# A change to a kernel

A Trainium2 kernel in raw Bass. Each change is traced through the code before it is run; then its result is given, and at the end why.

## The inputs

From the reference program:

~~~python
D_MODEL = 1024
BATCH = 1
SEQ = 256
DEPTH = 4
DEC_BATCH = 8
DEC_SEQ = 8
PAST_LEN = 2048
PAGE_SIZE = 128
F32 = jnp.float32
N_MIXERS = 3
N_A = (DEPTH + 2) // N_MIXERS
N_B = (DEPTH + 1) // N_MIXERS
N_C = DEPTH // N_MIXERS
EXPAND = 2
BRANCH = EXPAND * D_MODEL
CONV_W = 4
EPS = 1e-6
LRU_WIDTH = BRANCH
LRU_BLOCKS = 8
LRU_BLOCK = LRU_WIDTH // LRU_BLOCKS
LRU_C = 8.0
SSD_HEAD_DIM = 64
SSD_HEADS = BRANCH // SSD_HEAD_DIM
SSD_STATE = 128
SSD_GROUPS = 8
SSD_CONV_DIM = BRANCH + 2 * SSD_GROUPS * SSD_STATE
SSD_CHUNK = 128
HGRN_KEY_DIM = 128
HGRN_HEADS = BRANCH // HGRN_KEY_DIM
HGRN_VAL_DIM = BRANCH // HGRN_HEADS
HGRN_CHUNK = 16
N_MEM = 256
X_HEADS = 4
X_HEAD_DIM = D_MODEL // X_HEADS
kernel_name = 'hybrid_rglru_ssd_hgrn2_memxattn_step'
~~~

The reference program's inputs, by name, type and shape:

~~~text
x_prompt: float32 [1, 256, 1024]
x_sample: float32 [8, 8, 1024]
mem_prompt: float32 [1, 256, 1024]
state_rglru_conv: float32 [2, 8, 3, 2048]
state_rglru_h: float32 [2, 8, 2048]
state_ssd_conv: float32 [1, 8, 3, 4096]
state_ssd: float32 [1, 8, 32, 64, 128]
state_hgrn: float32 [1, 8, 16, 128, 128]
cache_mem_k: float32 [4, 8, 256, 4, 256]
cache_mem_v: float32 [4, 8, 256, 4, 256]
norm_g: float32 [4, 4, 1024]
mem_norm_g: float32 [4, 1024]
rg_w_in: float32 [2, 1024, 4096]
rg_conv_w: float32 [2, 4, 2048]
rg_conv_b: float32 [2, 2048]
rg_w_a: float32 [2, 8, 256, 256]
rg_b_a: float32 [2, 2048]
rg_w_x: float32 [2, 8, 256, 256]
rg_b_x: float32 [2, 2048]
rg_lambda: float32 [2, 2048]
rg_w_out: float32 [2, 2048, 1024]
ssd_w_in: float32 [1, 1024, 6176]
ssd_conv_w: float32 [1, 4, 4096]
ssd_conv_b: float32 [1, 4096]
ssd_dt_bias: float32 [1, 32]
ssd_a_log: float32 [1, 32]
ssd_d: float32 [1, 32]
ssd_norm_g: float32 [1, 2048]
ssd_w_out: float32 [1, 2048, 1024]
hg_w_in: float32 [1, 1024, 8192]
hg_lower_bounds: float32 [4, 2048]
hg_norm_g: float32 [1, 2048]
hg_w_out: float32 [1, 2048, 1024]
x_w_q: float32 [4, 1024, 1024]
x_w_k: float32 [4, 1024, 1024]
x_w_v: float32 [4, 1024, 1024]
x_w_o: float32 [4, 1024, 1024]
~~~

## The kernel

This version passes the check below. Parts that the changes do not touch are left out, as marked.

~~~python
from contextlib import ExitStack
import concourse.bass as bass
from concourse import mybir
F32 = mybir.dt.float32
F32R = mybir.dt.float32r
ALU = mybir.AluOpType
ACT = mybir.ActivationFunctionType
AX = mybir.AxisListType.X
P = 128
D = 1024
KD = D // P
BR = 2 * D
SEQ = 256
NB = 8
NL = 8
NS = NB * NL
NT = SEQ + NS
# ... lines 18 to 21 left out
GROUPS = 8
# ... lines 23 to 32 left out
MIX_UNITS, OUT_UNITS = 8 * GROUPS, 16
MIX_AT = [0, 104, 200, 312]
OUT_AT = 264
ATT_AT = [64, 168, 280, 376]
Q_AT = [80, 176, 288, 384]
# ... lines 38 to 45 stand in the diff
        return True
    if any(a <= n < q for a, q in zip(ATT_AT, Q_AT)):
        return True
    return any(a <= n < a + 2 or a + 10 <= n < a + 16 for a in NEXT_AT)
PARTED = [n for n in range(N_UNITS) if not whole(n)]
# ... lines 51 to 74 left out
def trunk(nc, A, RES):
    with ExitStack() as ctx:
        def sb(name, shape, dt=F32):
            return ctx.enter_context(nc.sbuf_tensor(name, shape, dt))
# ... lines 79 to 98 left out
        def past(name, n):
            _, scale, base = shared.get(name, (name, 1, 0))
            if scale > 1:
                n = n * scale
            return S(name), (n + base if base else n)
        def S(name):
            name = shared.get(name, (name,))[0]
            if name not in sems:
                sems[name] = ctx.enter_context(nc.semaphore(name))
            return sems[name]
# ... lines 109 to 117 left out
        ident, ones, upper = sb("ident", [P, P]), sb("ones", [P, P]), sb("upper", [P, P])
# ... lines 119 to 129 left out
        with ExitStack() as layout:
            def lay(name, shape, dt=F32):
                return layout.enter_context(nc.sbuf_tensor(name, shape, dt))
            Oh16, Ol16 = lay("Oh16", [P, 16, NT], F32R), lay("Ol16", [P, 16, NT], F32R)
# ... lines 134 to 140 left out
        with ExitStack() as layout:
            layout.enter_context(nc.sbuf_tensor("hg_below", [P, HG_PARTS], F32))
# ... lines 143 to 145 left out
        ps = ctx.enter_context(nc.psum_tensor("ps", [P, 8, 512], F32))
# ... lines 147 to 169 left out
        hi_ready, lo_ready, used = S("w_hi_ready"), S("w_lo_ready"), S("w_used")
# ... lines 171 to 179 left out
        def cols_of(w, c0):
            v = w.rearrange("(k p) n -> p k n", p=P)
            return lambda dst, q: (dst[:, 2 * q:2 * q + 2, :], v[:, 2 * q:2 * q + 2, bass.ds(c0, 256)])
# ... lines 183 to 187 left out
            return f
        def part_of(w, r0, c0):
            v = w[r0:r0 + 512, :].rearrange("(k p) n -> p k n", p=P)
            def f(dst, q):
# ... lines 192 to 202 stand in the diff
                to = dst.rearrange("p (t k) c -> p k t c", k=2)[:, k, :, h * P:(h + 1) * P]
                return to, v[:, 14 + k, 512 * h:512 * h + 512].rearrange("p (t c) -> p t c", t=4)
            return pairs if n < 7 else last_rows
        def gates_of(wa, wx, g):
# ... lines 207 to 225 left out
        block = ctx.enter_context(nc.Block())
        c = carver(2 * KD * NT)
        x_rows, mem_rows, par_rows = c(3, D), c(2, D), c(6, P)
# ... lines 229 to 234 left out
        rg_h0, rg_pack = [c(2, NB), c(2, NB)], [c(2, 36), c(2, 36)]
        rg_so, rg_hist, rg_fix = c(2, P), c(2, P), c(2, NB)
# ... lines 237 to 270 left out
        c(D)
        kb5 = c(D)
        at_k, at_v, at_kt, at_q = c(2, 2, 256), c(2, D), c(KD, 256), c(KD, NT)
# ... lines 274 to 278 left out
        at_kb = [c(D), c(D), c(D), work2[:, 3072:4096], work2[:, 4096:5120], gate_area[:, 0:D], kb5]
        EARLY, SQUARES = 6, 7
        at_kb += [cache_area[:, D * n:D * n + D] for n in range(5)]
# ... lines 282 to 285 left out
        rows = [("norm_g", "l j (t c) -> (l j t) c", 0, 0), ("rg_conv_w", "l k (t c) -> (l k t) c", 1, 0),
# ... lines 287 to 291 left out
        @block.sync
        def _(sp):
            blocks = Count()
            def put(load):
                m = blocks.n
                slot = m % SLOTS
                if m >= SLOTS:
                    sp.wait_ge(used, blocks.at() * 2 - 2 * (SLOTS - 1))
                for q in (1, 2, 3, 0):
                    dst, src = load(raw[:, slot], q)
                    sp.dma_start(dst, src).then_inc(landed[slot], 16)
                blocks.n += 1
# ... lines 304 to 316 left out
            def rg_store(l, i):
                cols = bass.ds(i * 256, 256)
                sp.wait_ge(*past("rg_so_ready", 8 * l + i + 1))
                flat = rg_so.rearrange("p t c -> p (t c)")
                for o, n, r in ((RES["rgc_p"][l, 0, :, cols], 3, 0),
                                (RES["rgc_s"][l].rearrange("b k c -> (b k) c")[:, cols], 24, 3),
                                (RES["rgh_p"][l, :, cols], 1, 27), (RES["rgh_s"][l, :, cols], 8, 28)):
                    sp.dma_start(o, flat[r:r + n, :]).then_inc(S("rg_stored"), 16)
# ... lines 325 to 327 left out
            def rg(l):
                wa, wx, w, wo = A["rg_w_a"][l], A["rg_w_x"][l], w_rg(l), A["rg_w_out"][l]
# ... lines 330 to 336 left out
                def u(i):
                    put(cols_of(w, i * 256))
                def gate(i):
                    put(cols_of(w, i * 256 + BR))
# ... lines 341 to 349 left out
                put(gates_of(wa, wx, 0))
                if l:
                    store_values(3)
                hist(1)
                if l == 0:
                    per_head()
                for i in range(1, GROUPS):
# ... lines 357 to 372 stand in the diff
                return last
            def ssd():
                st = A["state_ssd"][0].rearrange("b (g t h) p n -> g t (h p) b n", t=2, h=2)
                so = RES["ss_s"][0].rearrange("b (g t h) p n -> g t (h p) b n", t=2, h=2)
# ... lines 377 to 402 left out
                def out(p, b):
                    put(part_of(A["ssd_w_out"][0], 512 * p, 512 * b))
                for i in range(GROUPS):
                    put(pair_of(w_ssd, i * P + 2 * BR, i * P + 2 * BR + 1024))
# ... lines 407 to 410 left out
                    put(cols_of(w_ssd, i * 256 + BR))
# ... lines 412 to 415 left out
                    put(cols_of(w_ssd, i * 256))
# ... lines 417 to 436 left out
            def hg():
# ... lines 438 to 448 left out
                    if t == 1:
                        sp.wait_ge(*past("hg_sf_read", i * 2 + 2))
                        sp.dma_start(sq[i], hg_sf).then_inc(S("hg_stored"), 16)
                def block(i, n):
# ... lines 453 to 459 stand in the diff
                load(0, 0)
                load(0, 1)
                store_values(2)
                for n in range(4):
                    block(1, n)
                for i in range(1, GROUPS):
                    block(i + 1, 0)
                    block(i + 1, 1)
                    store(i - 1, 0)
                    load(i, 0)
                    block(i + 1, 2)
                    store(i - 1, 1)
                    load(i, 1)
                    block(i + 1, 3)
                block(GROUPS + 1, 0)
                block(GROUPS + 1, 1)
                store(GROUPS - 1, 0)
                store(GROUPS - 1, 1)
                block(GROUPS + 1, 2)
                block(GROUPS + 1, 3)
            def attention(layer, stores=None):
# ... lines 481 to 486 left out
                for h in range(XH):
                    put(cols_of(A["x_w_k"][layer], h * 256))
# ... lines 489 to 497 left out
                def values(layer, h0=0):
                    for h in range(h0, XH):
                        put(cols_of(A["x_w_v"][layer], h * 256))
                def query(h):
                    put(cols_of(A["x_w_q"][layer], h * 256))
# ... lines 503 to 533 left out
                if not last:
                    put(cols_of(A["x_w_v"][layer + 1], 0))
                for h in range(4 if last else 3):
                    put(cols_of(A["x_w_o"][layer], h * 256))
                for n in range(CACHED, 32):
                    cache(n)
                if not last:
                    put(cols_of(A["x_w_o"][layer], 768))
# ... lines 542 to 558 left out
        @block.tensor
        def _(pe):
            units = Count()
            fresh = []
            def halves(n=1):
                pe.wait_ge(hi_ready, parted(units.at(n)))
                pe.wait_ge(lo_ready, parted(units.at(n)))
            def done(mm, n=1):
                mm.then_inc(used, n)
                units.n += n
# ... lines 569 to 580 left out
            def three(out, wi, mh, ml, start, stop):
                pe.matmul(out, high(*wi), mh, start=start, stop=False)
                pe.matmul(out, high(*wi), ml, start=False, stop=False)
                return pe.matmul(out, low(*wi), mh, start=False, stop=stop)
            def project(bank, half, mh=Hh, ml=Hl, n=NT):
# ... lines 586 to 595 left out
                done(mm)
            def sum_square(n, bank, k, width=NT):
                pe.wait_ge(*past("sq_ready", n * KD + k + 1))
# ... lines 599 to 604 left out
            def sum_added(n, bank, upto, rest=()):
                pe.wait_ge(*past("sq_added", upto))
                mm = pe.matmul(ps[:, bank, 0:NT], ones[:], SQ[:, 0], start=True, stop=not rest)
                for k in rest:
                    pe.wait_ge(*past("sq_ready", n * KD + k + 1))
# ... lines 610 to 613 left out
            for n, tiles in enumerate(([par_rows[:, t, :] for t in range(4)], [par_rows[:, 4, :], par_rows[0:32, 5, :]])):
                for j, tile in enumerate(tiles):
                    r = tile.shape[0]
                    mm = pe.transpose(ps[:, n, j * P:j * P + r], tile, ident[0:r, 0:r])
                mm.then_inc(S("pro_full"), 1)
            pe.wait_ge(*past("in_x", 48))
            for k in range(KD):
                if k >= 6:
                    pe.wait_ge(*past("par_read", k - 5))
                for a in range(3):
                    mm = pe.transpose(ps[:, (2 + k) % 8, a * P:(a + 1) * P], x_rows[:, a, k * P:(k + 1) * P], ident[:])
# ... lines 625 to 627 left out
            for k in range(0, KD, 2):
                for a in range(4):
                    mm = pe.transpose(ps[:, 3 + k // 2, a * P:(a + 1) * P], mem_rows[:, a % 2, (k + a // 2) * P:(k + a // 2 + 1) * P], ident[:])
                mm.then_inc(S("pro_full"), 1)
            def rg(l):
                g0 = 8 * l
                def take_u(i):
# ... lines 635 to 640 left out
                    for t in range(2):
                        mm = pe.transpose(ps[:, 1, 320 + 32 * t:352 + 32 * t], rg_hist[0:32, t, :], ident[0:32, 0:32])
                    mm.then_inc(S("rg_ht_full"), 1)
                def take_gate(i):
                    if g0 + i:
                        pe.wait_ge(*past("rg_gate_read", g0 + i))
                    project(2, 0)
                    project(3, 1)
# ... lines 649 to 655 stand in the diff
                    if g0 + i:
                        pe.wait_ge(*past("rg_ri_read", g0 + i))
                    if i >= 2:
                        pe.wait_ge(*past("rg_so_ready", g0 + i - 1))
                    if l and i == 0:
                        pe.wait_ge(*past("at_v_ready", XH * DEPTH))
                    block = units.n // 2
                    pe.wait_ge(landed[block % SLOTS], 64 * (block // SLOTS + 1))
                    for m in range(2):
                        for j in range(2):
                            for k in range(2):
# ... lines 667 to 679 stand in the diff
                if l == 0:
                    sum_squares(1, 7, NMEM)
                take_gate(0)
                take_u(1)
                if l == 0:
                    pe.wait_ge(*past("rs_ready", 2))
                take_ri(0)
                for i in range(1, GROUPS):
                    take_gate(i)
                    if i >= 2:
                        pe.wait_ge(*past("rg_ri_read", g0 + i))
# ... lines 691 to 714 stand in the diff
                def time_steps():
                    pe.wait_ge(*past("in_wdt", 16))
                    pe.wait_ge(*past("at_v_ready", XH * 2))
                    for k in range(KD):
# ... lines 719 to 737 left out
                def take_bc(i, half):
# ... lines 739 to 749 left out
                    for t in range(4):
                        mm = pe.transpose(ps[:, 1, 320 + 24 * t:344 + 24 * t], sd_hist[0:24, t, :], ident[0:24, 0:24])
# ... lines 752 to 768 left out
                def turn(j):
# ... lines 770 to 776 left out
                    for T in range(2):
                        for t in range(2):
                            mm = pe.transpose(ps[:, 4, (2 * T + t) * P:(2 * T + t + 1) * P], sd_f[:, 2 + t, T * P:(T + 1) * P], ident[:])
                    mm.then_inc(S("sd_xt_full"), 1)
                    for t in range(3):
                        mm = pe.transpose(ps[:, 5, t * P:(t + 1) * P], sd_f[:, (2, 3, 0)[t], NT - P:NT], ident[:])
                    mm.then_inc(S("sd_xs_full"), 1)
                    for T in range(2):
                        mm = pe.transpose(ps[:, 6, T * P:(T + 1) * P], sd_f[:, 0, T * P:(T + 1) * P], ident[:])
# ... lines 786 to 789 left out
                def decays(j):
                    def dta(T, h, n, rows=slice(0, P)):
                        return sd_ta[rows, 1, T, 4 * j + h:4 * j + h + 1].broadcast_to([rows.stop - rows.start, n])
# ... lines 793 to 802 left out
                def turn_states(j):
                    for n, reads in enumerate((("sd_seg0_ready",), (), ("sd_seg1_ready", "sd_eo1_read"), ("sd_seg2_ready", "sd_eo2_read"))):
# ... lines 805 to 808 left out
                        for b in range(4):
                            mm = pe.transpose(ps[:, ST_BANK[n], b * P:(b + 1) * P], sd_s0[:, n // 2, 4 * (n % 2) + b, :], ident[:])
# ... lines 811 to 820 left out
                def turn_pack(j):
                    pe.wait_ge(*past("sd_in_read", j + 1))
                    for t in range(4):
                        mm = pe.transpose(ps[0:27, 2, t * P:(t + 1) * P], sd_pack[:, t, :], ident[:])
                    mm.then_inc(S("sd_so_full"), 1)
# ... lines 826 to 833 left out
                def outputs(j, t):
# ... lines 835 to 839 left out
                    for n in range(2):
                        h = 2 * t + n
                        rows = slice(64 * n, 64 * n + 64)
                        for T in range(2):
                            pe.matmul(ps[rows, bank, T * P:(T + 1) * P], sd_xt[:, T, h, :], sd_e[:, T, h, :], start=True, stop=True)
                        pe.matmul(ps[rows, bank, 256:320], sd_xt[sm, 2, h, :], sd_e[sm, 2, h, 0:64], start=True, stop=True)
                    pe.wait_ge(*past("sd_raw_read", j + 1))
                    own = ident[:].rearrange("p (g r) -> p g r", g=4)[:, :, 0:NL]
# ... lines 848 to 850 left out
                def gains(j):
                    for n, (bank, read) in enumerate(((7, None), (4, "sd_sf_read"), (5, "sd_y0_read"), (6, "sd_y1_read"))):
# ... lines 853 to 855 left out
                        rows = slice(64 + 32 * half, 96 + 32 * half)
                        xw = sd_xw[rows, 2, 2 * t:2 * t + 2, :].rearrange("p h c -> p (h c)")
                        pe.matmul(ps[:, bank, :], xw, sd_bm[rows, 4 * half:4 * half + 4, :].rearrange("p b n -> p (b n)"), start=True, stop=True).then_inc(S(f"sd_sn{n}_full"), 1)
# ... lines 859 to 864 left out
                def take_out(p, half, bank, added):
                    halves()
                    pe.wait_ge(*past("sd_o_ready", 2 * p + 2))
                    if added:
                        pe.wait_ge(*past("y_added", Y_DONE[0] + 2 * added))
                    for t in range(2):
                        for k in range(4):
                            o = 4 * (p % 2) + k
                            mm = three(ps[:, bank + t, 0:NT], (half, 4 * t + k), Oh[:, o, :], Ol[:, o, :], k == 0, k == 3)
                    done(mm)
                for i in range(GROUPS + 1):
# ... lines 876 to 878 left out
                    else:
                        pe.wait_ge(*past("sd_z_read", GROUPS))
                        take_out(2, 0, 0, 0)
# ... lines 882 to 895 left out
                    elif not projects:
                        take_out(2, 1, 0, 9)
# ... lines 898 to 903 left out
                    else:
                        take_out(2, 0, 0, 10)
# ... lines 906 to 909 left out
                    if j >= 0:
                        from_states(j)
                        prompt_states(j)
                        turn_pack(j)
# ... lines 914 to 919 left out
                    if i in SSD_OUT:
                        pe.wait_ge(*past("sd_so_ready", j + 1))
                        take_out(SSD_OUT[i][0], 0, 2, 2 * (i - 3))
                    if j >= 0:
                        gains(j)
                    if i in SSD_OUT:
                        take_out(SSD_OUT[i][0], 1, 2, 2 * (i - 3) + 1)
                sums(7)
                take_out(2, 1, 0, 11)
                pe.wait_ge(*past("sd_so_ready", GROUPS))
                for n in range(4):
# ... lines 931 to 935 left out
                    take_out(3, n % 2, LAST_OUT[n], 0)
            def hg():
# ... lines 938 to 951 left out
                def take_v(i, T):
                    if T == 0:
                        pe.wait_ge(*past("hg_f_read", i + 1))
                        halves(2)
# ... lines 956 to 961 left out
                    if T == 2:
                        done(mm, 2)
                def turn_and_score(i, h):
# ... lines 965 to 972 left out
                    for T in range(2):
                        pe.transpose(ps[:, 5, T * P:(T + 1) * P], hg_K[2 * h + T][:, 8, :], ident[:])
                    pe.transpose(ps[:, 5, 256:384], hg_k[:, h, NT - P:NT], ident[:])
                    pe.transpose(ps[0:64, 5, 256:384], hg_k[:, h, SEQ:NT], ident[:]).then_inc(S("hg_kt_full"), 1)
# ... lines 977 to 988 left out
                def turn_back(i, h):
# ... lines 990 to 994 left out
                    own = ident[:].rearrange("p (g r) -> p g r", g=4)[:, :, 0:16]
# ... lines 996 to 1031 left out
                        pe.wait_ge(*past("hg_osq_ready", i * 2 + (h + 1)))
                        pe.matmul(ps[:, 4 + h, 0:NT], ones[:], hg_osq[:, h, :], start=True, stop=True).then_inc(S("hg_ssq_full"), 1)
                bank_of = (0, 1, 2, 3, 6, 7, 4, 5)
                def take_out(quarters=range(4), ahead=0, last=True):
                    n = units.n + ahead
# ... lines 1037 to 1043 stand in the diff
                            j = 2 * q + k - k0
                            w, wlow = wh[:, parted(n) % HALVES, j], wl[:, n // 2 % SLOTS, j, half * P:(half + 1) * P]
                            out = ps[:, bank_of[2 * tp + half], 0:NT]
                            pe.matmul(out, w, Oh16[:, k, :], start=(k == 0), stop=False)
                            pe.matmul(out, w, Ol16[:, k, :], start=False, stop=False)
                            mm = pe.matmul(out, wlow, Oh16[:, k, :], start=False, stop=False)
                    if last:
                        done(mm)
                def take_last(half):
                    halves()
                    pe.wait_ge(*past("hg_o_ready", GROUPS))
                    for t in range(4):
                        for k in range(2):
                            mm = three(ps[:, bank_of[4 * half + t], 0:NT], (half, 2 * t + k), Oh16[:, 14 + k, :], Ol16[:, 14 + k, :], False, k == 1)
                        if t < 3:
                            mm.then_inc(S("hg_out"), 1)
                    done(mm)
# ... lines 1061 to 1091 left out
                take_out()
                take_out()
                turn_and_score(7, 0)
                pe.wait_ge(*past("hg_v_read", GROUPS))
                take_out()
                turn_back(7, 0)
                gain(7, 0, 0)
                take_out()
                outputs(7, 0)
                last_state(7, 0)
                take_out()
                turn_and_score(7, 1)
                gain(7, 0, 1)
                take_out()
                turn_back(7, 1)
                take_out((0, 1), 0, False)
# ... lines 1108 to 1110 left out
                take_out((0, 1), 1, False)
# ... lines 1112 to 1114 left out
                take_out((2, 3))
                sums(7)
                pe.wait_ge(*past("hg_sn_read", GROUPS * 4))
                take_out((2, 3))
                take_out()
                take_out()
                pe.wait_ge(*past("hg_rs_ready", GROUPS))
                for n in range(4):
                    take_out()
                take_last(0)
                take_last(1)
            def attention(L):
                def memory(n):
                    block = units.n // 2
                    pe.wait_ge(landed[block % SLOTS], 64 * (block // SLOTS + 1))
                    if L != 1 and n < 4:
# ... lines 1131 to 1138 stand in the diff
                        if n == 0:
                            pe.wait_ge(*past("mem_normal", 2 * KD * L + k + 1))
                        mm = pe.matmul(ps[:, n % 4, 0:NMEM], raw[:, block % SLOTS, k, n % 2 * P:(n % 2 + 1) * P], memh[:, k, :],
                                       start=(k == 0), stop=(k == KD - 1))
                    done(mm)
                def values(bank, a):
                    block = units.n // 2
                    pe.wait_ge(landed[block % SLOTS], 64 * (block // SLOTS + 1))
                    for k in range(KD):
                        mm = pe.matmul(ps[:, bank, 256 * a:256 * a + 256], memh[:, k, a * P:(a + 1) * P], raw[:, block % SLOTS, k, :],
                                       start=(k == 0), stop=(k == KD - 1))
                    if a:
                        done(mm, 2)
                def turn_memory(h):
# ... lines 1153 to 1155 left out
                    for c in range(2):
                        t = 2 * h + c
                        for a in range(2):
                            mm = pe.transpose(ps[:, 4 + h % 2, 256 * a + P * c:256 * a + P * (c + 1)], at_kt[:, t, a * P:(a + 1) * P], ident[:])
# ... lines 1160 to 1191 left out
                def turn_cache(n):
                    kb = cached(n)
                    for g in range(2):
                        if n:
                            pe.wait_ge(*past(f"at_kbt{g}_ready", seen + n))
                        for j in range(4):
                            c = 4 * g + j
                            mm = pe.transpose(ps[:, 4 + g, j * P:(j + 1) * P], kb[:, c * P:(c + 1) * P], ident[:])
                        mm.then_inc(S("at_kb_used" if g else "at_kbt_full"), 1)
                def cache_scores(n):
# ... lines 1202 to 1205 left out
                    for c in (0, 2, 4, 6, 1, 3, 5, 7):
                        rows = slice(32 * (c // 2), 32 * (c // 2) + 32)
                        mm = pe.matmul(ps[rows, 7, at:at + P], at_qz[:, b, c, :], at_kbt[:, n % 2, c, :],
# ... lines 1209 to 1216 left out
                def prompt_turn(T, g):
# ... lines 1218 to 1220 left out
                    for h in range(2):
                        for a in range(2):
                            mm = pe.transpose(ps[:, 6, (2 * h + a) * P:(2 * h + a + 1) * P], at_pp[:, 2 * g + h, a * P:(a + 1) * P], ident[:])
# ... lines 1224 to 1247 left out
                for a in range(2):
                    for hb in range(2):
                        mm = pe.transpose(ps[:, 6, a * 256 + hb * P:a * 256 + (hb + 1) * P], at_p[:, hb, a * P:(a + 1) * P], ident[:])
# ... lines 1251 to 1256 left out
                def turn_so(hb):
                    pe.wait_ge(*past("at_so_ready", 2 * L + hb + 1))
                    for c in range(2):
                        mm = pe.transpose(ps[:, 6 + hb, P * c:P * (c + 1)], at_so[:, hb, c * P:(c + 1) * P], ident[:])
                    mm.then_inc(S("at_so_full"), 1)
                for n in range(16):
# ... lines 1263 to 1266 left out
                    for h in range(XH):
                        rows = slice(32 * h, 32 * h + 32)
                        mm = pe.matmul(ps[rows, 4 + b // 4, 0:256], at_ptz[:, a, b, h, :], kb[:, h * 256:(h + 1) * 256],
# ... lines 1270 to 1299 left out
            for k in range(KD):
                pe.wait_ge(*past("x_ready", 2 * DEPTH * KD + k + 1))
                for a in range(3):
                    t0 = (0, P, NT - P)[a]
                    mm = pe.transpose(ps[:, k, a * P:(a + 1) * P], X[:, k, t0:t0 + P], ident[:])
                mm.then_inc(S("yt_full"), 1)
        @block.gpsimd
        def _(pool):
            steps = Chain(pool, S("pool_steps"))
            def mask(out, pattern, base, mult, op, src=None):
                steps.did(pool.affine_select(out=out, in_=out if src is None else src, pattern=pattern, compare_op=op,
                                             fill=0.0, base=base, channel_multiplier=mult))
                steps.sync()
            steps.did(pool.memset(ident[:], 1.0))
# ... lines 1314 to 1317 left out
            mask(ident[:], [[-1, P]], 0, 1, ALU.is_equal)
# ... lines 1319 to 1333 left out
            for r in (0, 64):
                rows = slice(r, r + 64)
                mask(s_block[rows], [[-NL, NB]], 0, 1, ALU.is_ge)
                mask(s_block[rows], [[NL, NB]], NL - 1, -1, ALU.is_ge)
# ... lines 1338 to 1354 left out
        @block.scalar
        def _(act):
# ... lines 1357 to 1359 left out
            def split():
# ... lines 1361 to 1363 left out
                if nx.n >= HALVES:
                    act.wait_ge(used, PARTED[nx.n - HALVES] + 1)
# ... lines 1366 to 1370 left out
            def ahead(n):
                upto(n, HALVES)
            def squares(n, src, k0=0):
                for k in range(KD):
                    src(k)
                    act.activation(SQ[:, k, 0:sq_width[0]], sq_src[0][:, k], ACT.Square).then_inc(S("sq_ready"), 1)
# ... lines 1377 to 1380 left out
            def root(n, bank, width=NT):
                act.wait_ge(*past("ssq_full", n + 1))
                act.wait_ge(*past("rs_used", n)) if n else None
                steps.did(act.activation(rs[:, 0:width], ps[:, bank, 0:width], ACT.Ln, bias=eps_c, scale=1.0 / D))
# ... lines 1385 to 1391 left out
            for name, how, tile, r0 in rows:
# ... lines 1393 to 1404 left out
            def rg(l):
                g0, base = 8 * l, MIX_AT[3 * l]
                def enter(i):
# ... lines 1408 to 1413 left out
                    ahead(base + 2 * U(i) + 2)
                def gate(i):
                    act.wait_ge(used, base + 2 * G(i) + 2)
                    act.activation(rg_gate[i % 2], ps[:, 2:4, 0:NT], ACT.Sigmoid).then_inc(S("rg_gate_sig"), 1)
                def gates(i):
                    r0 = base + 2 * R(i)
                    column = lambda c, j: rgc[:, c, l, 2 * i + j:2 * i + j + 1]
                    act.wait_ge(used, r0 + 1)
# ... lines 1422 to 1424 left out
                    act.wait_ge(used, r0 + 2)
# ... lines 1426 to 1447 left out
                def o_high(i):
                    act.wait_ge(*past("rg_o_done", g0 + i + 1))
                    act.activation(Oh16[:, 2 * i:2 * i + 2, :], rg_o, ACT.Copy).then_inc(S("rg_o_high"), 1)
# ... lines 1451 to 1457 left out
                ahead(base + 2 * G(0) + 2)
                enter(1)
                for i in range(1, GROUPS):
                    gates(i - 1)
                    ahead(base + 2 * G(i) + 1)
                    root_of(i - 1)
                    act.preload_act_table_set(SIG_SET)
                    gate(i)
                    ahead(base + 2 * G(i) + 2)
                    if i < GROUPS - 1:
# ... lines 1468 to 1482 stand in the diff
                def rows_of_steps():
                    act.wait_ge(*past("sd_dth_full", 1))
                    act.activation(sd_dth, ps[:, 4, 0:NT], ACT.Copy).then_inc(S("sd_dth_read"), 1)
                def steps_of_time():
                    act.wait_ge(*past("sd_dt_abs", 1))
# ... lines 1488 to 1498 left out
                def take_in(i):
                    act.wait_ge(used, SU(i) + 4)
# ... lines 1501 to 1504 left out
                def gate(i):
                    act.wait_ge(used, SU(i) + 6)
# ... lines 1507 to 1518 left out
                def o_high(j):
                    act.wait_ge(*past("sd_y_done", j + 1))
                    if j >= 4:
                        act.wait_ge(used, SU(5 if j < 6 else 7))
                    o = 2 * (j % 4)
                    act.activation(Oh[:, o:o + 2, :], sd_y, ACT.Copy).then_inc(S("sd_o_high"), 1)
                def exps(j):
                    def of_sums(bank, w, at, n):
                        rows = slice(64 * n, 64 * n + 64)
                        sums = ps[rows, bank, 0:4 * w].rearrange("p (t n c) -> p t n c", t=2, n=2)[:, :, n, :]
                        return act.activation(sd_eo[rows, :, at:at + w], sums, ACT.Exp)
                    for T in range(3):
# ... lines 1531 to 1534 left out
                        rows, w = (slice(0, P), P) if T < 2 else (slice(64, P), 64)
                        act.activation(sd_e[rows, T, :, 0:w], sd_e[rows, T, :, 0:w], ACT.Exp).then_inc(S(f"sd_exp{T}"), 1)
# ... lines 1537 to 1555 left out
                def first_out(i, h):
                    act.wait_ge(used, SU(i) + 7 + h)
# ... lines 1558 to 1619 left out
            def hg():
# ... lines 1621 to 1637 left out
                def body(i):
                    b, a = MIX_AT[2] + 8 * i, 2 * (i % 2)
                    act.wait_ge(used, b + 2)
# ... lines 1641 to 1646 left out
                    act.wait_ge(used, b + 4)
# ... lines 1648 to 1653 left out
                    act.wait_ge(used, b + 6)
# ... lines 1655 to 1674 left out
                    act.wait_ge(used, b + 8)
# ... lines 1676 to 1705 left out
                for t in range(KD):
                    if t % 4 < 3:
                        act.wait_ge(*past("hg_out", t % 4 + 1 + 3 * (t // 4)))
                    else:
                        act.wait_ge(used, OUT_AT + 15 + t // 4)
                    bank = (0, 1, 2, 3, 6, 7, 4, 5)[t]
                    act.activation(Y[:, t], ps[:, bank, 0:NT], ACT.Copy).then_inc(S("y_added"), 1)
                    act.activation(SQ[:, t, :], ps[:, bank, 0:NT], ACT.Square).then_inc(S("sq_ready"), 1)
            def attention(L):
                a0 = ATT_AT[L]
                def take(n):
                    act.wait_ge(used, a0 + n + 1)
                    act.activation(at_kt[:, n, :], ps[:, n % 4, 0:NMEM], ACT.Copy).then_inc(S("at_kvt_ready"), 1)
                def y_squares():
                    for k in range(KD):
                        act.wait_ge(*past("y_added", Y_DONE[0] + 24 + (1, 3, 3, 4, 5, 7, 7, 8)[k]))
                        act.activation(SQ[:, k, :], Y[:, k], ACT.Square).then_inc(S("sq_ready"), 1)
                def x_squares(n):
                    for k in range(KD):
# ... lines 1725 to 1727 left out
                        act.activation(SQ[:, k, :], X[:, k], ACT.Square).then_inc(S("sq_ready"), 1)
# ... lines 1729 to 1775 left out
                def keep_values(p):
                    act.wait_ge(used, NEXT_AT[L] + (10 + 2 * p if p else 2))
# ... lines 1778 to 1787 left out
                for t in range(KD):
                    upto(O_AT[L] + t + 2)
                    act.wait_ge(used, O_AT[L] + t + 1)
                    act.activation(Y[:, t], ps[:, t % 4, 0:NT], ACT.Copy).then_inc(S("at_y_ready"), 1)
                    for k in [t - 1] * (t > 0) + [t] * (t == KD - 1):
                        act.wait_ge(*past("at_y_ready", KD * L + k + 1))
                        act.activation(SQ[:, k, :], Y[:, k], ACT.Square).then_inc(S("sq_ready"), 1)
# ... lines 1795 to 1814 left out
        @block.vector
        def _(dve):
# ... lines 1817 to 1821 left out
            def copy(out, src):
                return ts(out, src, 1.0, None, MUL)
# ... lines 1824 to 1864 left out
            def add_squares(n, tiles=KD):
                for k in range(1, tiles):
                    wait("sq_ready", n * KD + k + 1)
# ... lines 1868 to 1877 left out
            copy(par[:, 0:4, :], ps[:, 0, :].rearrange("p (a n) -> p a n", a=4)).then_inc(S("par_read"), 1)
            wait("pro_full", 2)
            did(copy(par[:, 4, :], ps[:, 1, 0:P]))
            copy(par[:, 5, 0:32], ps[:, 1, P:P + 32]).then_inc(S("par_read"), 1)
            sync()
            wait("par_read", 2)
            for j in range(3):
                did(copy(rgc[:, j], par[:, 2, 32 * j:32 * j + 32].rearrange("p (l t) -> p l t", l=2)))
# ... lines 1886 to 1896 left out
            for k in range(KD):
                bank = (2 + k) % 8
                wait("pro_full", 3 + k)
                did(copy(X[:, k, 0:SEQ], ps[:, bank, 0:SEQ]))
                copy(X[:, k, SEQ:NT], ps[:, bank, 320:384]).then_inc(S("x_ready"), 1)
# ... lines 1902 to 1912 left out
            for k in range(KD):
                wait("pro_full", 11 + k // 2)
                copy(memn[:, k], ps[:, 3 + k // 2, 256 * (k % 2):256 * (k % 2) + 256]).then_inc(S("mem_ready"), 1)
# ... lines 1916 to 1934 left out
                    ts(memh[:, k], memn[:, k], par[:, 5, L * 8 + k:L * 8 + k + 1], None, MUL).then_inc(S("mem_normal"), 1)
            def rg(l):
                g0 = 8 * l
                def outs(i):
# ... lines 1939 to 1946 stand in the diff
                    wait("rg_ht_full", g0 + i + 1)
                    wait("rg_u_in", g0 + i + 1)
                    ht = ps[:, 1, 320:384].rearrange("p (t c) -> p t c", t=2)
                    did(copy(samples(own, SC)[:, :, :, 0:3], ht[:, :, 0:24].rearrange("p t (b k) -> p t b k", b=NB)))
                    copy(rg_h0[i % 2], ht[:, :, 24:32]).then_inc(S("rg_ht_read"), 1)
# ... lines 1952 to 1968 left out
                    did(copy(pack[:, :, 0:3], own[:, :, SEQ:SEQ + 3]))
                    copy(pack[:, :, 3:27].rearrange("p t (b k) -> p t b k", b=NB), samples(own, SC)[:, :, :, NL:SEG]).then_inc(S("rg_in_read"), 1)
                def gate(i):
                    wait("rg_gate_sig", g0 + i + 1)
                    tt(rg_gate[i % 2], rg_gate[i % 2], ps[:, 2:4, 0:NT], MUL).then_inc(S("rg_gate_read"), 1)
# ... lines 1974 to 1978 left out
                def scan(i):
                    pack = rg_pack[i % 2]
# ... lines 1981 to 1992 left out
                    did(copy(pack[:, :, 27:28], rg_r[:, :, SEQ - 1:SEQ]))
                    copy(pack[:, :, 28:36], by_seq(rg_r)[:, :, :, NL - 1]).then_inc(S("rg_pack_ready"), 1)
                def product(i):
                    g = rg_gate[i % 2]
                    if g0 + i:
                        wait("rg_o_ready", g0 + i)
                    tt(rg_o, rg_r, g, MUL).then_inc(S("rg_o_done"), 1)
                def o_low(i):
# ... lines 2001 to 2003 left out
                    tt(Ol16[:, 2 * i:2 * i + 2, :], rg_o, Oh16[:, 2 * i:2 * i + 2, :].bitcast(F32), SUB).then_inc(S("rg_o_ready"), 1)
# ... lines 2005 to 2026 left out
                wait("rg_o_ready", g0 + GROUPS)
                memory_norm(3 * l)
                outs(7)
            def ssd():
# ... lines 2031 to 2037 left out
                did(tt(sd_sel, ident[:, 0:32], ident[:, 32:64], ADD))
                for r in (64, 96):
                    sync()
                    ins = tt(sd_sel, sd_sel, ident[:, r:r + 32], ADD)
# ... lines 2042 to 2059 left out
                def history(i):
# ... lines 2061 to 2064 left out
                    copy(samples(sd_in, SC)[:, :, :, 0:3], ht).then_inc(S("sd_ht_read"), 1)
# ... lines 2066 to 2082 left out
                def pack(i):
                    if i:
                        wait("sd_so_full", i)
                    did(copy(sd_pack[:, :, 0:3], sd_in[:, :, SEQ:SEQ + 3]))
                    copy(sd_pack[:, :, 3:27].rearrange("p t (b k) -> p t b k", b=NB), samples(sd_in, SC)[:, :, :, NL:SEG]).then_inc(S("sd_in_read"), 1)
                def last_rows(j):
# ... lines 2089 to 2091 left out
                    copy(sd_so[0:27], ps[0:27, 2, :].rearrange("p (t c) -> p t c", t=4)).then_inc(S("sd_so_ready"), 1)
# ... lines 2093 to 2099 left out
                def col(j, c, T, rows=slice(0, P)):
                    return sd_ta[rows, c, T, 4 * j:4 * j + 4]
                def turned(j):
# ... lines 2103 to 2106 left out
                    did(copy(sd_bt[sm, 2, :], ps[sm, 5, 256:384]))
# ... lines 2108 to 2178 left out
                def add_out(unit, b, h, bank):
                    dve.wait_ge(used, unit + 1)
# ... lines 2181 to 2233 left out
            def hg():
# ... lines 2235 to 2240 left out
                def turned(i, h):
# ... lines 2242 to 2245 left out
                    did(copy(hg_kp[:, 0, :], ps[:, 5, 256:384]))
                    did(copy(hg_kt, ps[:, 5, 0:256].rearrange("p (t c) -> p t c", t=2)))
# ... lines 2248 to 2278 left out
                def finish(i):
# ... lines 2280 to 2284 left out
                    did(copy(Oh16[:, 2 * i:2 * i + 2, :], hg_o))
# ... lines 2286 to 2288 left out
                    tt(Ol16[:, 2 * i:2 * i + 2, :], hg_o, Oh16[:, 2 * i:2 * i + 2, :].bitcast(F32), SUB).then_inc(S("hg_o_ready"), 1)
# ... lines 2290 to 2298 left out
                def sums_of_logs(i):
# ... lines 2300 to 2305 left out
                    did(copy(hg_gt[:, :, 0:16], ends[:, :, :, 15]))
                    did(copy(hg_gt[:, :, 16:24], ends_s[:, :, :, 7]))
# ... lines 2308 to 2315 left out
                    did(copy(Bd[:].rearrange("p (h t) c -> p h t c", h=2), B))
                    did(copy(hg_A[:, :, 1:9].rearrange("p (h t) c -> p h t c", h=2), B))
# ... lines 2318 to 2388 left out
            def attention(L):
# ... lines 2390 to 2399 left out
                def take_keys(h):
# ... lines 2401 to 2403 left out
                    copy(at_k[:, h % 2], two_halves(4 + h % 2)).then_inc(S("at_k_ready"), 1)
# ... lines 2405 to 2408 left out
                if L == 0:
                    for p in range(XH):
                        dve.wait_ge(used, ATT_AT[L] + KD + 2 * p + 2)
                        copy(at_v[:, :, 256 * p:256 * p + 256], two_halves(p)).then_inc(S("at_v_ready"), 1)
                wait("h_ready", KD * (2 * L + 2))
                did(dve.memset(work[:, 2048:4096], 0.0))
                for t in range(KD):
                    dve.wait_ge(used, Q_AT[L] + t + 1)
# ... lines 2417 to 2419 left out
                for b in range(4):
                    ins = copy(at_qz.rearrange("p (g b) c q -> p g b c q", g=2)[:, :, b, :, NL * b:NL * (b + 1)],
# ... lines 2422 to 2442 left out
                def prompt_turned(T, g):
                    wait("at_ppt_full", 4 * L + 2 * T + g + 1)
                    copy(at_ppt[:, 2 * g:2 * g + 2, :, T * P:(T + 1) * P], ps[:, 6, :].rearrange("p (h a m) -> p h a m", h=2, a=2)).then_inc(S("at_ppt_read"), 1)
                prompt_max(0)
                for n in range(16):
# ... lines 2448 to 2450 left out
                    copy(at_kbt[:, n % 2, 4:8, :], ps[:, 5, :].rearrange("p (c m) -> p c m", c=4)).then_inc(S("at_kbt1_ready"), 1)
# ... lines 2452 to 2542 left out
~~~

## The check

Each version is built for the chip and then run in the instruction-level simulator with its race detector on. The run must end, and the outputs must be finite and agree with the reference within bounds. A version can fail by a data race, a semaphore race, a deadlock, NaN or inf, wrong values, a read of memory that it has not written, or a refusal by the build. The simulator fills memory that was never written with NaN and refuses most reads of bytes that still belong to an earlier tile.

## Change 1, to the kernel above

~~~diff
--- before.py
+++ after.py
@@ -38,8 +38,9 @@
 NEXT_AT = [n + 8 for n in Q_AT[:3]]
 O_AT = [n + 2 for n in NEXT_AT] + [Q_AT[3] + 8]
 N_UNITS = 400
-U, G, R = (lambda i: max(3 * i - 1, 0)), (lambda i: min(3 * i + 1, 22)), (lambda i: min(3 * i + 3, 23))
-RG_OUT = 24
+U, G, R = (lambda i: max(3 * i - 1, 0)), (lambda i: min(3 * i + 1, 22)), (lambda i: 3 * i + 3)
+def rg_out(u):
+    return 2 * 23 + u if u < 2 else 2 * 24 + u
 def whole(n):
     gates = [2 * R(i) for i in range(GROUPS)]
     if any(a <= n < a + MIX_UNITS and (n - a) // 2 * 2 in gates for a in (MIX_AT[0], MIX_AT[3])):
@@ -192,11 +193,11 @@
                 t, k = q // 2, 2 * (q % 2)
                 return dst[:, 4 * t + k:4 * t + k + 2, :], v[:, k:k + 2, c0 + 256 * t:c0 + 256 * t + 256]
             return f
-        HG_PAIRS = [(k, tp) for tp, k0, k1 in ((0, 0, 8), (1, 0, 8), (0, 8, 14), (1, 8, 14), (2, 0, 14), (3, 0, 14)) for k in range(k0, k1, 2)]
-        def hg_out_of(w, n):
+        OUT_PAIRS = [(k, tp) for tp, k0, k1 in ((0, 0, 8), (1, 0, 8), (0, 8, 14), (1, 8, 14), (2, 0, 14), (3, 0, 14)) for k in range(k0, k1, 2)]
+        def out_of(w, n):
             v = w.rearrange("(k p) n -> p k n", p=P)
             def pairs(dst, q):
-                k, tp = HG_PAIRS[4 * n + q]
+                k, tp = OUT_PAIRS[4 * n + q]
                 return dst[:, 2 * q:2 * q + 2, :], v[:, k:k + 2, 256 * tp:256 * tp + 256]
             def last_rows(dst, q):
                 h, k = q // 2, q % 2
@@ -357,16 +358,17 @@
                     gate(i)
                     if i < GROUPS - 1:
                         u(i + 1)
+                    else:
+                        put(out_of(wo, 0))
                     put(gates_of(wa, wx, i))
                     if i < GROUPS - 1:
                         hist(i + 1)
                     if i >= 3:
                         rg_store(l, i - 3)
-                for kc in range(2):
-                    for c in range(4):
-                        put(cols_of(wo[kc * D:(kc + 1) * D, :], c * 256))
-                        if kc == 0 and c == 2:
-                            rg_store(l, 5)
+                for n in range(1, 8):
+                    put(out_of(wo, n))
+                    if n == 2:
+                        rg_store(l, 5)
                 def last():
                     rg_store(l, 6)
                     rg_store(l, 7)
@@ -453,7 +455,7 @@
                     if i < GROUPS:
                         put(cols_of(w_hg, i * 256 + (3, 0, 1, 2)[n] * BR))
                     else:
-                        put(hg_out_of(w, 4 * (i - GROUPS) + n))
+                        put(out_of(w, 4 * (i - GROUPS) + n))
                 for n in range(4):
                     block(0, n)
                 sp.wait_ge(*past("h_ready", 5 * KD))
@@ -649,7 +651,8 @@
                 def turn_pack(i, bank):
                     pe.wait_ge(*past("rg_pack_ready", g0 + i + 1))
                     for t in range(2):
-                        mm = pe.transpose(ps[0:36, bank, t * P:(t + 1) * P], rg_pack[i % 2][:, t, :], ident[:])
+                        out = ps[0:36, bank, t * P:(t + 1) * P] if bank else ps[0:36, t, NT:NT + P]
+                        mm = pe.transpose(out, rg_pack[i % 2][:, t, :], ident[:])
                     mm.then_inc(S("rg_so_full"), 1)
                 def take_ri(i):
                     pe.wait_ge(*past("rg_conv_done", g0 + i + 1))
@@ -667,13 +670,23 @@
                                 w = raw[:, block % SLOTS, 2 * k + j, m * P:(m + 1) * P]
                                 mm = pe.matmul(ps[:, 4 + 2 * m + j, 0:NT], w, rg_u[i % 2][:, k, :], start=(k == 0), stop=(k == 1))
                         done(mm)
-                def take_out(kc, t):
+                def take_out(n):
                     halves()
-                    for k in range(KD):
-                        if t == 0 and k % 2 == 0:
-                            pe.wait_ge(*past("rg_o_ready", g0 + 4 * kc + k // 2 + 1))
-                        mm = three(ps[:, t, 0:NT], (t % 2, k), Oh16[:, KD * kc + k, :], Ol16[:, KD * kc + k, :],
-                                   kc == 0 and k == 0, kc == 1 and k == KD - 1)
+                    for q in range(4):
+                        k0, tp = OUT_PAIRS[4 * (n // 2) + q]
+                        if tp == 0 and n % 2 == 0:
+                            pe.wait_ge(*past("rg_o_ready", g0 + k0 // 2 + 1))
+                        for k in range(k0, k0 + 2):
+                            mm = three(ps[:, 2 * tp + n % 2, 0:NT], (n % 2, 2 * q + k - k0), Oh16[:, k, :], Ol16[:, k, :], k == 0, False)
+                    done(mm)
+                def take_last(half):
+                    halves()
+                    pe.wait_ge(*past("rg_o_ready", g0 + GROUPS))
+                    for t in range(4):
+                        for k in range(2):
+                            mm = three(ps[:, 4 * half + t, 0:NT], (half, 2 * t + k), Oh16[:, 14 + k, :], Ol16[:, 14 + k, :], False, k == 1)
+                        if t < 3:
+                            mm.then_inc(S("rg_out"), 1)
                     done(mm)
                 fresh.append(KD * (0 if l == 0 else 6))
                 take_u(0)
@@ -691,24 +704,23 @@
                         turn_pack(i - 2, 4)
                     if i < GROUPS - 1:
                         take_u(i + 1)
-                    take_ri(i)
-                for t in range(KD):
-                    if t == 0:
+                    else:
                         pe.wait_ge(*past("rg_u_in", g0 + GROUPS))
                         pe.wait_ge(*past("rg_ht_read", g0 + GROUPS))
-                    if t == 2:
-                        pe.wait_ge(*past("rg_gate_read", g0 + GROUPS))
-                    if t == 4:
+                        take_out(0)
+                        take_out(1)
+                    take_ri(i)
+                pe.wait_ge(*past("rg_gate_read", g0 + GROUPS))
+                for n in range(2, 14):
+                    if n == 6:
                         pe.wait_ge(*past("rg_ri_read", g0 + GROUPS))
                         turn_pack(6, 7)
-                    if t == 7:
+                    if n == 10:
                         pe.wait_ge(*past("rg_so_ready", g0 + 7))
-                    take_out(0, t)
-                for t in range(KD):
-                    take_out(1, t)
-                    if t == 2:
-                        pe.wait_ge(*past("sq_ready", (2 + 12 * l) * KD + 1))
-                        turn_pack(7, 0)
+                    take_out(n)
+                take_last(0)
+                take_last(1)
+                turn_pack(7, 0)
             def ssd():
                 fresh.append(2 * KD)
                 sm = slice(64, P)
@@ -1037,7 +1049,7 @@
                     halves(1 + ahead)
                     block, half = (n - OUT_AT) // 2, n % 2
                     for q in quarters:
-                        k0, tp = HG_PAIRS[4 * block + q]
+                        k0, tp = OUT_PAIRS[4 * block + q]
                         if tp == 0 and half == 0:
                             pe.wait_ge(*past("hg_o_ready", k0 // 2 + 1))
                         for k in range(k0, k0 + 2):
@@ -1131,8 +1143,6 @@
                         pe.wait_ge(*past("sq_ready", (2 + 4 * L) * KD + n + 1))
                     if L == 1 and n == 0:
                         pe.wait_ge(*past("y_added", Y_DONE[0] + 30))
-                    if L in (0, 3) and n == 0:
-                        pe.wait_ge(*past("rg_so_ready", 8 * (1 if L == 0 else 2)))
                     if n >= 4:
                         pe.wait_ge(*past("at_kvt_ready", KD * L + n - 3))
                     for k in range(KD):
@@ -1468,15 +1478,18 @@
                         enter(i + 1)
                     o_high(i - 1)
                 gates(7)
-                ahead(base + 2 * RG_OUT + 1)
+                ahead(base + rg_out(3))
                 root_of(7)
-                ahead(base + 2 * RG_OUT + 2)
+                ahead(base + rg_out(4))
+                ahead(base + rg_out(5))
                 o_high(7)
-                ahead(base + 2 * RG_OUT + 4)
+                for n in range(6, 13):
+                    ahead(base + rg_out(n))
                 for t in range(KD):
-                    n = base + 2 * RG_OUT + KD + t + 1
-                    ahead(n - 1)
-                    act.wait_ge(used, n)
+                    if t % 4 < 3:
+                        act.wait_ge(*past("rg_out", 6 * (l > 0) + t % 4 + 1 + 3 * (t // 4)))
+                    else:
+                        act.wait_ge(used, base + rg_out(14 + t // 4) + 1)
                     act.activation(Y[:, t], ps[:, t, 0:NT], ACT.Copy).then_inc(S("y_added"), 1)
                     act.activation(SQ[:, t, :], ps[:, t, 0:NT], ACT.Square).then_inc(S("sq_ready"), 1)
             def ssd():
@@ -1939,8 +1952,8 @@
                     wait("rg_so_full", g0 + i + 1)
                     if g0 + i:
                         wait("rg_stored", (g0 + i) * 64)
-                    bank = (4, 7, 0)[max(i - 5, 0)]
-                    copy(rg_so[0:36], ps[0:36, bank, 0:256].rearrange("p (t c) -> p t c", t=2)).then_inc(S("rg_so_ready"), 1)
+                    rows = ps[0:36, 0:2, NT:NT + P] if i == 7 else ps[0:36, 7 if i == 6 else 4, 0:256].rearrange("p (t c) -> p t c", t=2)
+                    copy(rg_so[0:36], rows).then_inc(S("rg_so_ready"), 1)
                 def conv(i):
                     own, u, pack = rg_in[i % 2], rg_u[i % 2], rg_pack[i % 2]
                     tap = lambda k, j: par[:, 1, l * 64 + k * 16 + 2 * i + j:l * 64 + k * 16 + 2 * i + j + 1]
~~~

### Trace

1. The hunks, in order.
   - Constants: `R(7)` goes from 23 to 24, and `RG_OUT` becomes `rg_out(u)`.
   - `HG_PAIRS`/`hg_out_of` become `OUT_PAIRS`/`out_of`.
   - Sync: `out_of(wo, 0)` is put before the last gates block, then blocks 1 to 7, with `rg_store(l, 5)` at n == 2.
   - hg loader: rename only.
   - PE `turn_pack`: with bank 0 it now writes `ps[0:36, t, NT:NT + P]`, banks 0 and 1, columns 320:448.
   - PE `take_out(n)`/`take_last(half)`: banks 0 to 7, new semaphore `rg_out`.
   - PE order: `take_out(0)`, `take_out(1)` before `take_ri(7)`; `turn_pack(7, 0)` last, without its `sq_ready` wait.
   - hg rename.
   - `memory`: the `rg_so_ready` wait for L in (0, 3) goes.
   - ACT: new `ahead` calls, and waits on `rg_out`.
   - DVE `outs(7)`: reads `ps[0:36, 0:2, NT:NT + P]`.

2. Do the unit numbers agree among the queues? `U(7)=20`, `G(7)=22` and `R(7)=24`, so out block 0 is block 23 with units 46 and 47, gates block 24 has units 48 and 49, and blocks 25 to 31 have units 50 to 63. `rg_out(0)=46`, `rg_out(1)=47`, `rg_out(2)=50`, `rg_out(15)=63`. Sync puts gate(7), `out_of(wo, 0)`, gates(7), then n = 1..7: the same order, and `MIX_UNITS` is 64. `whole()` uses `2 * R(i)` = 48, so the out units are parted and the gates stay whole. The numbers agree.

3. Do the weights match the indices? `out_of` pair q puts rows k, k+1 at `dst[:, 2q:2q+2]`, columns 256·tp. `take_out(n)` reads `(n % 2, 2 * q + k - k0)` and writes bank `2 * tp + n % 2`. First trip n=0: pairs k0 = 0, 2, 4, 6, tp 0, bank 0, started at k=0. Middle n=6: block 3 holds (10,1), (12,1), (0,2), (2,2), so banks 2 and 4. Last n=13: block 6 holds tp 3, k0 = 6 to 12, bank 7. Every bank gets k = 0..13, then `take_last` adds 14 and 15 with stop at `k == 1`. `last_rows` stores tile t, k at index 2t+k, columns 512h, which `take_last` reads as `(half, 2 * t + k)`. The sums are complete.

4. Can a first matmul clear another open group's bits? Each bank holds one group. `turn_pack(6, 7)` comes at n=6 and bank 7's group starts at n=11 after `rg_so_ready >= g0+7`. `turn_pack(7, 0)` comes after all stops. By the Trainium skill's PSUM page the clear removes bits and leaves data. No sum is lost.

5. Does the early work read or overwrite live banks? Banks 0 and 1 are entered after `rg_u_in` and `rg_ht_read` at g0+8; banks 2 and 3 after `rg_gate_read` g0+8; banks 4 and 5 after `rg_ri_read` g0+8. For bank 4, `take_ri(7)` waited for `rg_so_ready` g0+6, so outs(5) is finished. Banks 6 and 7 follow g0+7. Closed by those waits. The history columns are 320:384 while `take_out` writes 0:320, so the `rg_ht_read` wait orders two uses of one bank whose columns are disjoint.

6. Can the early units hang? Units 46 and 47 need `rg_o_ready` up to g0+4, from rounds long past. ACT runs `ahead(base + 46)` before `gates(7)` waits on used base+49. Block 2 needs o(6): `o_high(6)` precedes `gates(7)`. `o_high(7)` follows `ahead(base + rg_out(5))`, while PE needs g0+8 only in `take_last`. `HALVES` and GpSimd's low splits are left out; no printed line forms a cycle.

7. Do the `rg_out` counts fit? Each layer adds 3 per half, 6 in all. ACT waits for 1, 2, 3, then used base+63, then 4, 5, 6, then base+64; layer 1 adds 6. PE finishes in order, so each value names one bank's last matmul. This holds.

8. Is `turn_pack(7, 0)` ordered after ACT's reads of banks 0 and 1? The loop `act.activation(Y[:, t], ps[:, t, 0:NT], ACT.Copy)` and the Square start on bank 0 once `rg_out` is 1, on bank 1 once it is 2. PE runs on through `take_last(1)` and then waits only for `rg_pack_ready` g0+8, a DVE increment made before o(7) and so before any of these reads. The removed `sq_ready` wait was what told PE that ACT had finished bank 0. `halves()` in `take_last(1)` waits for splits; the printed ACT code has no split inside the loop, the last being `ahead(base + rg_out(12))` before it. So nothing printed orders ACT's reads of banks 0 and 1 with the transposes into partitions 0:36 of them. Columns differ (0:320 against 320:448), but the PSUM page says a collision goes by bank and quadrant, disjoint columns included. In time ACT probably gets clear first, since about forty matmuls lie between; that is not an order.

9. Is `outs(7)` ordered with the next writer of bank 0? DVE runs `memory_norm(3 * l)` and then `outs(7)`. In `memory(0)` for L = 0, PE waits for landed, `sq_ready` 17 and `mem_normal`. `sq_ready` 17 shows that ACT finished bank 0; `mem_normal` comes before `outs(7)`. The removed `rg_so_ready >= 8` was the wait for DVE's copy. PE therefore goes from `turn_pack(7, 0)` towards `memory(0)`, whose matmuls write `ps[:, 0, 0:NMEM]`, as DVE reads `ps[0:36, 0:2, 320:448]`: same bank, quadrants 0 and 1. Here the two are close in time, as the transposes release the copy and PE alike. Whether unseen lines of `attention` put a wait before `memory(0)` is not printed.

10. Is `outs(7)`'s operand legal and written? The `[36, 2, 128]` access steps one bank (512 elements) in a later dim, fp32, inside `ps`; both t parts are written by the two transposes, and `rg_so_full` g0+8 follows the second. Its bytes are sound.

11. Weighing: arithmetic, counts and waits for the projection hold. Two removed waits leave PE against ACT, in banks 0 and 1, and PE against DVE, in bank 0, with nothing ordering them; only the columns keep them apart. The second pair is likely to overlap on the real schedule. The forecast is a PSUM bank conflict in the race class; a checker going by bytes alone would let the version through.

Verdict before the run: it fails with a data race (chance of passing: 35 in 100).

### Result

The version failed with a data race.

~~~text
PsumBankConflict: PSUM bank conflict (core 0): PE WRITE(ps) and the earlier Activation READ(ps) both use PSUM bank 0, partitions 0-31, and nothing orders them: the earlier instruction is Activation instruction #212 and engine PE is only synchronized with Activation instructions through #210.
Prior Instruction I-17184 : ACT Activation out=[dt.float32@work_set+2560:[[16288, 128], [1, 320]]] in=[dt.float32@ps_set:[[4096, 128], [1, 320]], 0, 1, 0] func=ActivationFunctionType.Square  update:S[sq_ready]++1
Current Instruction I-3232 :  PE Matmult wait:S[rg_pack_ready]>=8 out=[dt.float32@ps_set+320:[[4096, 36], [1, 128]]] in=[dt.float32@ident_set:[[128, 128], [1, 128]], dt.float32@work_set+15368:[[16288, 128], [1, 36]]] start_tensor_calc=True stop_tensor_calc=True is_transpose=True tile_size=(128, 64) tile_position=(0, 0) 
~~~

## Trying a fix

Step 8 found it: I-3232 is the t = 0 transpose of `turn_pack(7, 0)`, I-17184 ACT's Square of bank 0, which the removed `sq_ready` wait ordered. Bank 1 now needs that count plus one. Step 9's removed `rg_so_ready` wait in `memory` must return too.

~~~diff
--- before.py
+++ after.py
@@ -721,4 +721,5 @@
                 take_last(0)
                 take_last(1)
+                pe.wait_ge(*past("sq_ready", (2 + 12 * l) * KD + 2))
                 turn_pack(7, 0)
             def ssd():
@@ -1144,4 +1145,6 @@
                     if L == 1 and n == 0:
                         pe.wait_ge(*past("y_added", Y_DONE[0] + 30))
+                    if L in (0, 3) and n == 0:
+                        pe.wait_ge(*past("rg_so_ready", 8 * (1 if L == 0 else 2)))
                     if n >= 4:
                         pe.wait_ge(*past("at_kvt_ready", KD * L + n - 3))
~~~

The count with + 2 covers ACT's Squares of banks 0 and 1, which need only `rg_out` increments from `take_last(0)`, so the new wait closes no cycle. The restored wait holds `memory(0)` and `memory(1)` behind `outs(7)`, whose transposes are issued earlier. The remaining risk is left-out code: a write to bank 1 before `memory(0)`, or a second fault in layer 1 that the first one hid. Both seem less likely than a pass. Chance of passing: 83 in 100.

The patched version passed the check.

The pass confirms that the two waits together leave no conflict that the check reports and close no cycle; the patched version was not run on a chip. The patch cures the fault by order and keeps the new banks and columns. It gives up the freedom of `turn_pack(7, 0)` to run beside ACT's reads of banks 0 and 1. No run tested the restored `rg_so_ready` wait alone. The risk named at bank 1 was a guess at left-out lines.

## Why change 1 failed

The Trainium skill's PSUM page counts a conflict between two engines by bank and quadrant, so moving to columns 320:448 does not keep the transposes clear of ACT's reads of the same bank. Before the change, the wait for `(2 + 12 * l) * KD + 1` stood before `turn_pack(7, 0)`, which wrote bank 0 alone.

On a chip an overlap would raise `PSUM_COLLISION` and spoil data, disjoint columns included. Whether these two overlap in time is not run; `take_last(1)`'s 24 matmuls lie between, so it is possible rather than certain.

The trace in hindsight. The forecast was right. Step 8 decided it. The result settles its doubt about `halves()` in `take_last(1)`: PE was synchronized with ACT only through #210, short of the Square, #212.

Step 6 rested on left-out split lines. Step 9's second pair, PE against DVE in bank 0, was not reported; the run stopped earlier, and left-out `attention` lines might order it. The patched version restores its wait, so its pass does not show whether the pair would have been reported.

To carry over. When a change moves a PSUM write to free columns of a bank and drops a wait, check that it is still ordered, before or after, against every other engine's access to that bank and quadrant.
